# A change to a kernel

A Trainium2 kernel in Tile. Each change is traced through the code before it is run; then its result is given, and at the end why.

## The inputs

From the reference program:

~~~python
D_MODEL = 1024
BATCH = 1
SEQ = 512
DEPTH = 1
N_META = 16
GRID_W = 64
Q_BLOCK = 128
ROPE_THETA = 10000.0
MLA_HEADS = 4
Q_LORA = 256
KV_LORA = 128
NOPE_DIM = 128
ROPE_DIM = 64
V_DIM = 128
QK_DIM = NOPE_DIM + ROPE_DIM
GQA_HEADS = 4
GQA_KV_HEADS = 2
GQA_DIM = 128
AXIAL_HALF = GQA_DIM // 2
MLA_WIDTH = MLA_HEADS * V_DIM
GQA_WIDTH = GQA_HEADS * GQA_DIM
MIX_WIDTH = MLA_WIDTH + GQA_WIDTH
IN_SPLITS = (Q_LORA, KV_LORA, ROPE_DIM, GQA_HEADS * GQA_DIM, GQA_KV_HEADS * GQA_DIM, GQA_KV_HEADS * GQA_DIM)
IN_COLS = sum(IN_SPLITS)
IN_OFFSETS = tuple(int(o) for o in np.cumsum(IN_SPLITS)[:-1])
N_EXPERTS = 32
TOP_K = 4
D_FF = D_MODEL
SWIGLU_LIMIT = 7.0
SWIGLU_ALPHA = 1.702
RMS_EPS = 1e-6
LN_EPS = 1e-5
DEEPNORM_ALPHA = (2.0 * DEPTH) ** 0.25
DEEPNORM_BETA = (8.0 * DEPTH) ** -0.25
CHUNK = 64
N_PREV_CHUNKS = 8
BAND = (N_PREV_CHUNKS + 1) * CHUNK
HEAD_DIM = 64
H_A = 8
H_B = 4
V_DIM_B = 2 * HEAD_DIM
W_A = H_A * HEAD_DIM
QK_B = H_B * 2 * HEAD_DIM
REL_CLIP = 128
def setup_inputs(seed=0):
    out = dict(first_inputs(seed))
    for name, value in second_inputs(seed + 1).items():
        if name != "x":
            out[name + "_2"] = value
    return out
def setup_inputs(seed=0):
    import zlib
    import numpy as np
    out = dict(_drawn_inputs(seed))
    spreads = {}
    factors = {'b_router': 3.862,
     'b_gate_up': 8.0,
     'b_down': 5.836,
     'b_gate_2': 6.491,
     'rel_bias_2': 3.876,
     'lambda_q1_2': 8.0,
     'lambda_k1_2': 8.0,
     'lambda_q2_2': 64.0,
     'lambda_k2_2': 51.616,
     'subln_g_2': 5.459,
     'ln1_b_2': 2.712,
     'ln2_b_2': 2.797}
    for name, (base, spread) in spreads.items():
        noise = np.random.default_rng([zlib.crc32(name.encode()), seed]).standard_normal(out[name].shape)
        drawn = base * np.exp(spread * noise) if base else spread * noise
        out[name] = __import__('jax').numpy.asarray(drawn.astype(out[name].dtype))
    for name, factor in factors.items():
        out[name] = (out[name] * factor).astype(out[name].dtype)
    return out
~~~

## The kernel

This version passes the check below. Parts that the changes do not touch are left out, as marked.

~~~python
from contextlib import ExitStack
import numpy as np
import concourse.bass as bass
import concourse.tile as tile
from concourse import mybir
from concourse._compat import with_exitstack
F32 = mybir.dt.float32
F32R = mybir.dt.float32r
BF16 = mybir.dt.bfloat16
I32 = mybir.dt.int32
U32 = mybir.dt.uint32
AF = mybir.ActivationFunctionType
# ... lines 13 to 16 left out
P = 128
D = 1024
S = 512
NT = S // P
NM = 16
L = S + NM
KD = D // P
# ... lines 24 to 39 left out
def _constants():
    parts = {}
    p = np.arange(P)
    parts["tri"] = (p[:, None] < p[None, :]).astype(np.float32)
    mk = np.zeros((P, S), np.float32)
    mk[:64, S - 64:] = NEG
    parts["mask"] = mk
    parts["iota"] = np.broadcast_to(np.arange(P, dtype=np.float32), (P, P))
    t = np.arange(NT)[None, :, None] * P + p[:, None, None]
    parts["pid"] = (t * 4 + np.arange(4)[None, None, :] - BIG).reshape(P, 16)
    parts["pm"] = (p % NE).astype(np.float32)[:, None]
    parts["inv2"] = np.broadcast_to(np.float32(500000.0) ** (-np.arange(0, 16, 2, dtype=np.float32) / np.float32(16)), (P, 8))
# ... lines 52 to 57 left out
    meta = np.broadcast_to(np.minimum(p, NM - 1)[:, None], (P, 1))
    pos = np.concatenate([tok + NM, meta], 1)
# ... lines 60 to 64 left out
    parts["c1"], parts["s1"] = c1.reshape(P, -1), s1.reshape(P, -1)
    parts["ca"] = np.concatenate([cr, cc], -1).reshape(P, -1)
    parts["sa"] = np.concatenate([sr, sc], -1).reshape(P, -1)
    off, o = {}, 0
    for k, v in parts.items():
        off[k] = (o, v.shape[1])
        o += v.shape[1]
    return np.ascontiguousarray(np.concatenate([v.astype(np.float32) for v in parts.values()], 1)), off
_CST, _OFF = _constants()
_LONG = _OFF["c1"][0]
class Stream:
    def __init__(self, tc):
# ... lines 77 to 84 left out
        self.n_dma = self.n_split = self.n_got = self.n_free = 0
# ... lines 86 to 88 left out
        self.hl_pools[key], self.hl_of[key] = (pool, n), []
    def add(self, src, a, b):
        self.src.append(src)
        self.shape.append((a, b))
    def _oldest(self, pools, of, done, j):
        best = None
        for key, (_, n) in pools.items():
            if key and j >= self.tail:
                continue
            last = of[key][-n] if len(of[key]) >= n else -1
            if last < done and (best is None or last < best[0]):
                best = (last, key)
        return best and best[1]
    def _raw_key(self):
        if self.n_dma >= min(len(self.src), self.limit):
            return None
        return self._oldest(self.raw_pools, self.raw_of, self.n_split, self.n_dma)
    def _hl_key(self):
        if self.n_split >= len(self.src) or self.n_split >= self.n_dma and self._raw_key() is None:
            return None
        return self._oldest(self.hl_pools, self.hl_of, self.n_free, self.n_split)
    def dma(self, n=1 << 30):
        while self.n_dma < n:
            key = self._raw_key()
            if key is None:
                return
            j = self.n_dma
            a, b = self.shape[j]
            pool, bufs = self.raw_pools[key]
            t = pool.tile([P, CH], F32, tag="raw", bufs=bufs, name="raw")
            s = self.src[j]
            if callable(s):
                s = s()
            d = t[:, :a * b].rearrange("p (a b) -> p a b", a=a)
            if isinstance(s, list):
                w = b // len(s)
                for i, x in enumerate(s):
                    self.nc.sync.dma_start(out=d[:, :, i * w:(i + 1) * w], in_=x)
            elif j in self.halves:
                for i in range(2):
                    self.nc.sync.dma_start(out=d[:, i * a // 2:(i + 1) * a // 2], in_=s[:, i * a // 2:(i + 1) * a // 2])
            else:
                self.nc.sync.dma_start(out=d, in_=s)
            self.raw[j] = t
            self.raw_of[key].append(j)
            self.n_dma += 1
    def split(self, n=1 << 30, ahead=True):
        while self.n_split < n and self._hl_key() is not None:
            for _ in self.split_steps(1):
                pass
            if ahead:
                self.dma()
    def split_steps(self, m, lows=None):
        nc = self.nc
        j = self.n_split
        self.dma(j + 1)
        key = self._hl_key()
        pool, bufs = self.hl_pools[key]
        a, b = self.shape[j]
        t = self.raw.pop(j)
        hi = pool.tile([P, CH], F32R, tag="whi", bufs=bufs, name="whi")
        lo = pool.tile([P, CH], F32R, tag="wlo", bufs=bufs, name="wlo")
        w = a * b // m
        for i in range(m):
            sl = slice(i * w, (i + 1) * w)
            nc.scalar.activation(out=hi[:, sl], in_=t[:, sl], func=AF.Copy)
            eng = lows[i] if lows else nc.gpsimd if j in self.on_pool else nc.vector
            eng.tensor_tensor(out=lo[:, sl], in0=t[:, sl], in1=hi[:, sl].bitcast(F32), op=ALU.subtract)
            if i == m - 1:
                self.hl[j] = (hi, lo)
                self.hl_of[key].append(j)
                self.n_split += 1
            yield
    def get(self, keep=0, n=1 << 30):
        j = self.n_got
        self.n_free = j - keep
        self.split(max(j + 1, n))
        assert self.n_split > j
        a, b = self.shape[j]
        hi, lo = self.hl.pop(j)
        self.n_got += 1
        return (hi[:, :a * b].rearrange("p (a b) -> p a b", a=a),
                lo[:, :a * b].rearrange("p (a b) -> p a b", a=a))
    def release(self):
        self.n_free = max(self.n_free + 1, 0)
        self.split()
def bcast_rows(ap, n, offset=0):
    return bass.AP(tensor=ap.tensor, offset=ap.offset + offset, ap=[[0, P], [1, n]])
@with_exitstack
def tile_kernel(ctx: ExitStack, tc: tile.TileContext, a, out, cst):
    nc = tc.nc
    ctx.enter_context(tc.manual_schedule())
    def open_pool(stack, name, **kw):
        kw.setdefault("reuse_waits", "tile")
        return stack.enter_context(tc.tile_pool(name=name, bufs=kw.pop("bufs", 1), **kw))
    keep = open_pool(ctx, "keep")
    main = open_pool(ctx, "main")
    small = open_pool(ctx, "small", bufs=6)
    ps_ = ExitStack()
    ps = [None]
    dram = ctx.enter_context(tc.tile_pool(name="dram", bufs=1, space=DRAM))
    def bank(name="b"):
        return ps[0].tile([P, 512], F32, tag="b", bufs=3, name=name)
    def xbank(name="x"):
        return ps[0].tile([P, 512], F32, tag="x", bufs=1, name=name)
    def dbank(name="s"):
        return ps[0].tile([P, 2, 512], F32, tag="s", bufs=2, name=name)
    h_d = dram.tile([S, D], F32, name="h_d")
    h1_d = dram.tile([S, D], F32, name="h1_d")
    pairs_d = dram.tile([S * 4, D], F32, name="pairs_d")
    x1_d = dram.tile([S, D], F32, name="x1_d")
    r2_d = dram.tile([8, 640], F32, name="r2_d")
    st = Stream(tc)
    st.open_raw(0, main, NBUF_RAW)
    st.open_hl(0, main, NBUF_HL)
    def add_rows(w, r0, r1, c0, c1, kt=None):
        n = (r1 - r0) // P
        kt = kt or n
        for k in range(0, n, kt):
            src = w[r0 + k * P:r0 + (k + kt) * P, c0:c1].rearrange("(k p) c -> p k c", p=P)
            st.add(src, kt, c1 - c0)
    w_in = a["w_in"][0]
    for c0, c1 in ((0, 448), (960, 1472), (448, 960)):
        add_rows(w_in, 0, D, c0, c1, 4)
    w_o = a["w_o"][0]
    for c in range(2):
        add_rows(w_o, 512, 1024, c * 512, c * 512 + 512)
    add_rows(a["w_q_b"][0], 0, 256, 0, 768)
    add_rows(a["w_kv_b"][0], 0, 128, 0, 1024)
    for c in range(2):
        add_rows(w_o, 0, 512, c * 512, c * 512 + 512)
    def add_expert(stream, e):
        for c in range(2):
            for k in range(0, KD, 2):
                def gu(c=c, k=k):
                    w = a["w_gate_up"][0, bass.ds(e(), 1)] if callable(e) else a["w_gate_up"][0, e:e + 1]
                    return w[:, k * P:(k + 2) * P, c * 1024:(c + 1) * 1024].rearrange("o (k p) f -> p (o k) f", p=P)
                stream.add(gu, 2, 1024)
        for k in range(0, KD, 2):
            def dn(k=k):
                w = a["w_down"][0, bass.ds(e(), 1)] if callable(e) else a["w_down"][0, e:e + 1]
                return w[:, k * P:(k + 2) * P].rearrange("o (k p) f -> p (o k) f", p=P)
            stream.add(dn, 2, 1024)
    st.halves.update((0, 1))
    st.on_pool.update(j for j in range(2, len(st.src)) if j != 3)
    order_reg = {}
    def in_place(v):
        if v not in order_reg:
            order_reg[v] = nc.values_load(ordi[0:1, v:v + 1], engines=[mybir.EngineType.SP], min_val=0, max_val=NE - 1)
        return order_reg[v]
    st.on_pool.update(len(st.src) + j for j in (5, 9))
    for v in range(NE):
        if v == FIRST:
            st.limit = len(st.src)
        add_expert(st, v if v < FIRST else (lambda v=v: in_place(v)))
        st.on_pool.update(range(len(st.src) - 12, len(st.src)) if v == PAIR else [len(st.src) - 2])
    n_moe = len(st.src)
    st.tail = n_moe
    w2 = a["w_in_2"][0]
    add_rows(w2, 0, D, 1024, 1536, 4)
    n2 = len(st.src)
    for j in range(4):
        st.add([w2[:, c + j * P:c + (j + 1) * P].rearrange("(k p) c -> p k c", p=P) for c in (0, 512)], KD, 2 * P)
    for h in range(4):
        for k in range(2):
            st.add([w2[k * 512:(k + 1) * 512, c + h * P:c + (h + 1) * P].rearrange("(k p) c -> p k c", p=P) for c in (1536, 2048, 2560)], 4, 3 * P)
# ... lines 255 to 286 left out
    ident = keep.tile([P, P], F32, name="ident")
# ... lines 288 to 295 left out
    def evac_split(src, hi, lo):
        nc.scalar.activation(out=hi, in_=src, func=AF.Copy)
        nc.vector.tensor_tensor(out=lo, in0=src, in1=hi.bitcast(F32), op=ALU.subtract)
    def evac_split_scale(src, hi, lo, g):
        nc.scalar.activation(out=hi, in_=src, func=AF.Copy, scale=g)
        nc.vector.scalar_tensor_tensor(out=lo, in0=src, scalar=g, in1=hi.bitcast(F32), op0=ALU.mult, op1=ALU.subtract)
    def transposes(dst, src_cols, n):
        for j, s in enumerate(src_cols):
            nc.tensor.transpose(dst[:, j, :n], s, ident[:n, :n])
# ... lines 305 to 311 left out
    def ln_steps(x, g, b, dst, n=P, eps=1e-5, stats=None, add=None, cut=1, halves=False):
        stt = small.tile([P, 2, 6], F32, tag="bnst", name="bnst") if stats is None else stats
        mv = small.tile([P, 2], F32, tag="bnmv", name="bnmv")
        rs = small.tile([P, 1], F32, tag="bnrs", name="bnrs")
        for j in range(2 if stats is None else 0):
# ... lines 317 to 320 left out
        for c in range(cut):
            sl = (slice(None), slice(c * D // cut, (c + 1) * D // cut))
            nc.vector.scalar_tensor_tensor(out=x[sl], in0=x[sl], scalar=mv[:n, 0:1], in1=g[:n][sl], op0=ALU.subtract, op1=ALU.mult)
            if add:
                nc.scalar.mul(x[sl], x[sl], rs[:n])
                yield
# ... lines 327 to 329 left out
            if halves:
                yield
# ... lines 332 to 362 left out
    xs.append(z34.rearrange("p a b -> p (a b)"))
# ... lines 364 to 366 left out
    st.dma(1)
    nc.sync.dma_start(out=xs[1], in_=a["x"][0, P:2 * P])
    st.dma(2)
    nc.sync.dma_start(out=xs[2], in_=a["x"][0, 2 * P:3 * P])
    st.dma(3)
    nc.sync.dma_start(out=xs[3], in_=a["x"][0, 3 * P:4 * P])
    nc.sync.dma_start(out=xs[4][:NM], in_=a["meta_tokens"])
    from concourse.masks import make_identity
    make_identity(nc, ident)
# ... lines 376 to 384 left out
    def h_norm(i):
        n = P if i < NT else NM
# ... lines 387 to 392 left out
    def h_turn(i):
        n = P if i < NT else NM
# ... lines 395 to 402 left out
    def project(i, acc, c0, w, chunk, ks, passes=(0, 1, 2)):
        n = P if i < NT else NM
# ... lines 405 to 411 left out
    def project_z(i):
        n = P if i < NT else NM
# ... lines 414 to 428 left out
        nc.scalar.activation(out=z0[i][:n, lo:448], in_=acc[:n, lo:448], func=AF.Copy)
# ... lines 430 to 436 left out
    steps = st.split_steps(2, (nc.vector, nc.gpsimd))
    next(steps)
# ... lines 439 to 442 left out
    for _ in st.split_steps(2, (nc.gpsimd, nc.gpsimd)):
        pass
    st.dma()
# ... lines 446 to 488 left out
    def latent_rows():
        ss = [small.tile([P, 2], F32, tag="ss2", name="ss2") for _ in range(5)]
        for i in range(5):
            n, z = (P if i < NT else NM), z0[i]
# ... lines 493 to 496 left out
        for i in range(5):
            n, lo = (P, 0) if i < NT else (NM, 1)
            nc.vector.tensor_scalar(out=ss[i][:n, lo:], in0=ss[i][:n, lo:], scalar1=1e-6, scalar2=None, op0=ALU.add)
            pow_mhalf(ss[i][:n, lo:], n, 2 - lo)
        yield
        for i in range(5):
            n, z = (P if i < NT else NM), z0[i]
            rope_rows(z[:n, 384:448].unsqueeze(1), c1[:n, i], s1[:n, i], 1, 64, z[:n, 448:512], pz, n)
            nc.scalar.activation(out=z[:n, 384:448], in_=z[:n, 448:512], func=AF.Copy)
        for i in range(5):
            n, z = (P if i < NT else NM), z0[i]
# ... lines 508 to 510 left out
    def latent_turn(i):
        n, z = (P if i < NT else NM), z0[i]
        k0 = 0 if i < NT else 2
        b = four(tbank())
        for k in range(k0, 4):
            nc.tensor.transpose(b[:, k, :n], z[:n, k * P:(k + 1) * P], ident[:n, :n])
        sl = (slice(None), slice(0, 2), slice(i * P, i * P + n))
        if i < NT:
            evac_split(b[:, :2, :n], qa[:, 0][sl], qa[:, 1][sl])
        evac_split(b[:, 2:, :n], mT_h[sl], mT_l[sl])
    rot = {}
    def qk_rows(i, acc, H, tab, key):
        n = P if i < NT else NM
        r = (pz if key == "k" else gqp).tile([P, H * P], F32, tag="rot" + key, bufs=5 if key == "k" else 2, name="rot" + key)
        sq = pz.tile([P, 512], F32, tag="sq", name="sq")
        ss = small.tile([P, 4], F32, tag="ss", name="ss")
        rope_rows(acc[:n, :H * P].rearrange("p (h w) -> p h w", h=H), tab[:n, 0, i], tab[:n, 1, i], H, P, r[:n, :H * P], pz, n,
                  lambda: nc.scalar.activation(out=sq[:n, :H * P], in_=acc[:n, :H * P], func=AF.Square))
        nc.vector.tensor_reduce(out=ss[:n, :H], in_=sq[:n, :H * P].rearrange("p (h d) -> p h d", h=H), axis=AX.X, op=ALU.add)
        nc.vector.tensor_scalar(out=ss[:n, :H], in0=ss[:n, :H], scalar1=1.0 / P, scalar2=1e-6, op0=ALU.mult, op1=ALU.add)
        pow_mhalf(ss[:n, :H], n, H)
        rot[key, i] = r
        def finish():
            for h in range(H):
                v = r[:n, h * P:(h + 1) * P]
                nc.scalar.mul(v, v, ss[:n, h:h + 1])
            yield
        return finish()
    def q_turn(i):
        b = four(bank("tr") if ps[0] else tbank())
        r = rot["q", i]
        transposes(b, [r[:, h * P:(h + 1) * P] for h in range(4)], P)
        sl = slice(i * P, (i + 1) * P)
        evac_split(b, qT_h[:, :, sl], qT_l[:, :, sl])
    def k_turn(h):
        b = four(tbank())
        transposes(b, [rot["k", i][:, h * P:(h + 1) * P] for i in range(NT)], P)
        evac_split(flat(b), kT_h[:, h, :S], kT_l[:, h, :S])
        if h:
            b = tbank()
            for h in range(2):
                nc.tensor.transpose(b[:, h * NM:(h + 1) * NM], rot["k", NT][:NM, h * P:(h + 1) * P], ident[:NM, :NM])
            v = b[:, :2 * NM].rearrange("p (h n) -> p h n", h=2)
            evac_split(v, kT_h[:, :, S:], kT_l[:, :, S:])
    steps = latent_rows()
    next(steps)
    st.release()
    for i in range(2, 5):
        project_kv(i, LO)
    axial_tables(0)
    for _ in steps:
        pass
    ckv = st.get(n=5)
    axial_tables(1)
    st.split(6)
    late = []
    for i in range(5):
        n = P if i < NT else NM
        project_kv(i, HI)
        evac_split(accs[i][:n, 256:512], v_h[:n, i], v_l[:n, i])
        latent_turn(i)
        late.append(qk_rows(i, accs[i], 2, tk, "k"))
    for f in late:
        next(f)
    c0, c1_ = st.get(n=6), st.get(keep=1, n=6)
    late = {}
    def q_rows(i):
        late[i] = qk_rows(i, accs[i], 4, tq, "q")
    def q_finish(i):
        next(late.pop(i))
    for i in range(NT):
        accs[i] = psz.tile([P, 512], F32, tag="zk", bufs=4, name="zq")
        project(i, accs[i], 0, 512, c0, LO)
        if i == 1:
            k_turn(0)
        if i == 2:
            k_turn(1)
        if i > 1:
            q_turn(i - 2)
        if i:
            q_finish(i - 1)
        project(i, accs[i], 0, 512, c1_, HI)
        q_rows(i)
    sa_.close()
# ... lines 595 to 601 stand in the diff
        def scores(j):
            s = dbank("sc")
            terms = s_terms(*units[j])
            for c in range(2):
                o = s[:, c, :L // 2]
                sl = slice(c * (L // 2), (c + 1) * (L // 2))
                for m, (lh, ll, rh, rl) in enumerate(terms):
                    mm3(o, lh, ll, rh[:, sl], rl[:, sl], m == 0, m == len(terms) - 1)
            return s[:, :, :L // 2]
        def exps(j, sv):
            mx = small.tile([P, 1], F32, tag="mx", name="mx")
            nc.vector.tensor_reduce(out=mx, in_=sv, axis=AX.XY, op=ALU.max, negate=True)
            pr = pool.tile([P, L], F32, tag="pr", bufs=4, name="pr")
            den = small.tile([P, 1], F32, tag="den", name="den")
            nc.scalar.activation(out=pr.rearrange("p (a b) -> p a b", a=2), in_=sv, func=AF.Exp, bias=mx, accum_out=den)
            probs[j] = (pr, den)
        def norm(j):
            pr, den = probs[j]
            nc.vector.reciprocal(out=den, in_=den)
            nc.vector.tensor_scalar(out=pr, in0=pr, scalar1=den, scalar2=None, op0=ALU.mult)
        def turn(j):
            u = j % 2
            if u == 0:
                pt[0] = pool.tile([P, NT + 1, 2, P], F32R, tag="pth", bufs=2, name="pth")
                pt[1] = pool.tile([P, NT + 1, 2, P], F32R, tag="ptl", bufs=2, name="ptl")
# ... lines 627 to 647 stand in the diff
            if t % 2 == 0:
                return
            m = (j // 2) % 2
            if m == 0:
                oacc[0] = bank("oT")
            o = oacc[0][:, m * 2 * P:(m + 1) * 2 * P]
            for k in range(NT + 1):
                n = P if k < NT else NM
                vh, vl = v_of(h, k, n)
                ph, pl = (pt[i][:n, k].rearrange("p u n -> p (u n)") for i in range(2))
                mm3(o, vh, vl, ph, pl, k == 0, k == NT)
            if m:
                late.append(finish(order[j // 2 - 1:j // 2 + 1], oacc[0]))
        late = []
        for j in range(N + 3):
            if first and j in first:
                first[j]()
            sv = scores(j) if j < N else None
            got = turn(j - 2) if 0 <= j - 2 < N else None
            if sv is not None:
                exps(j, sv)
            if 0 <= j - 1 < N:
                norm(j - 1)
            if got:
                low(j - 2, *got)
            if 0 <= j - 3:
                accum(j - 3)
# ... lines 675 to 680 stand in the diff
    def finisher(pool, oT_h, oT_l, sqs, g0):
        started = set()
        def finish(pairs, o):
            (h0, p0), (h1, _) = pairs
            parts = []
            for (h, p), w in (((h0, 0), S),) if h0 == h1 else (((h0, p0), S // 2), ((h1, p0), S // 2)):
                sl = slice(p * w, (p + 1) * w)
                so = slice(0, w) if h == h0 else slice(w, S)
                parts.append((o[:, so], oT_h[:, h, sl], oT_l[:, h, sl], go[:, g0 + h:g0 + h + 1]))
            for src, hi, lo, g in parts:
                nc.scalar.activation(out=hi, in_=src, func=AF.Copy, scale=g)
            sq = pool.tile([P, S], F32, tag="sqo", name="sqo")
            nc.scalar.activation(out=sq, in_=o, func=AF.Square)
            yield 1
            for src, hi, lo, g in parts:
                nc.vector.scalar_tensor_tensor(out=lo, in0=src, scalar=g, in1=hi.bitcast(F32), op0=ALU.mult, op1=ALU.subtract)
            if h0 == h1:
                dst, terms = sqs, [sq]
            else:
                dst, terms = sqs[:, p0 * S // 2:(p0 + 1) * S // 2], [sq[:, :S // 2], sq[:, S // 2:]]
            new = not started & {p for _, p in pairs}
            started.update(p for _, p in pairs)
            terms = terms if new else [dst] + terms
            if len(terms) == 1:
                nc.scalar.copy(dst, terms[0])
            else:
                nc.vector.tensor_tensor(out=dst, in0=terms[0], in1=terms[1], op=ALU.add)
            for x in terms[2:]:
                nc.vector.tensor_tensor(out=dst, in0=dst, in1=x, op=ALU.add)
        return finish
    def token_rms(sqs):
        b = bank("ssq")
        for t in range(NT):
            nc.tensor.matmul(b[:, 2 * t:2 * t + 2], sqs[:, t * P:(t + 1) * P], ones, start=True, stop=True)
        r = small.tile([P, NT], F32, tag="trms", name="trms")
        nc.vector.tensor_scalar(out=r, in0=b[:, :2 * NT].rearrange("p (t u) -> p t u", u=2)[:, :, 0], scalar1=1.0 / 512, scalar2=1e-6, op0=ALU.mult, op1=ALU.add)
        pow_mhalf(r, P, NT)
        return r
    pb_ = ExitStack()
    pb = open_pool(pb_, "pb")
    oT_h = pb.tile([P, 4, S], F32R, name="oTg_h")
    oT_l = pb.tile([P, 4, S], F32R, name="oTg_l")
    sqs = pb.tile([P, S], F32, name="sqs_g")
    res = [pb.tile([P, D], F32, tag="resg", bufs=4, name="resg") for _ in range(NT)]
    for t in range(NT):
        nc.sync.dma_start(out=res[t], in_=h_d[t * P:(t + 1) * P])
    def g_terms(h, t):
        sl = slice(t * P, (t + 1) * P)
        return [(qT_h[:, h, sl], qT_l[:, h, sl], kT_h[:, h // 2], kT_l[:, h // 2])]
    def g_v(h, kt, n):
        sl = (slice(0, n), kt, slice((h // 2) * P, (h // 2 + 1) * P))
        return v_h[sl], v_l[sl]
    gp = {}
    def g_proj(c, t, ks):
        if (c, 0) not in gp:
            s0, s1_ = dbank(), dbank()
            for u, o in enumerate((s0[:, 0], s1_[:, 0], s0[:, 1], s1_[:, 1])):
                gp[c, u] = o
            gp["w"] = st.get(n=9)
        wh, wl = gp["w"]
# ... lines 741 to 750 stand in the diff
            g_proj(c, t, range(4) if c or t > 1 else (3,))
            if c == 0 and t == 0:
                rg = token_rms(sqs)
                for u in range(NT):
                    nc.scalar.mul(res[u], res[u], ALPHA)
                st.split()
            rs = res[t][:, c * 512:(c + 1) * 512]
            nc.vector.scalar_tensor_tensor(out=rs, in0=gp[c, t], scalar=rg[:, t:t + 1], in1=rs, op0=ALU.mult, op1=ALU.add)
            if c:
                nc.gpsimd.dma_start(out=h_d[t * P:(t + 1) * P], in_=res[t])
    pb_.close()
    gq.close()
    SM = float(192 ** -0.5)
    mo = open_pool(b1, "mo")
    oT_l = mo.tile([P, 4, S], F32R, name="oTm_l")
    sqs = mo.tile([P, S], F32, name="sqs_m")
    pm_ = ExitStack()
    pm = open_pool(pm_, "pm")
    mq_h = pm.tile([P, 4, S], F32R, name="mq_h")
    mq_l = pm.tile([P, 4, S], F32R, name="mq_l")
    mk_h = pm.tile([P, 4, L], F32R, name="mk_h")
    mk_l = pm.tile([P, 4, L], F32R, name="mk_l")
    mr_h = pm.tile([P, 2, S], F32R, name="mr_h")
    mr_l = pm.tile([P, 2, S], F32R, name="mr_l")
    mv_h = pm.tile([P, 5, S], F32R, name="mv_h")
    mv_l = pm.tile([P, 5, S], F32R, name="mv_l")
    def evac_scaled(src, hi, lo, s):
        nc.scalar.activation(out=hi, in_=src, func=AF.Copy, scale=s)
        nc.vector.scalar_tensor_tensor(out=lo, in0=src, scalar=s, in1=hi.bitcast(F32), op0=ALU.mult, op1=ALU.subtract)
    pr_ = ExitStack()
    pr0 = open_pool(pr_, "pr0")
    wh, wl = st.get()
    wh4 = wh.rearrange("p k (h c) -> p k h c", h=4)
    wl4 = wl.rearrange("p k (h c) -> p k h c", h=4)
    qrot = []
    for t in range(NT):
        b = bank("qr")[:, :256].rearrange("p (h c) -> p h c", h=4)
        for k in range(2):
            sl = (slice(None), k, slice(t * P, (t + 1) * P))
            mm3(b, qa[:, 0][sl], qa[:, 1][sl], wh4[:, k, :, P:], wl4[:, k, :, P:], k == 0, k == 1)
        r = pr0.tile([P, 256], F32, tag="qrot", bufs=4, name="qrot")
        rope_rows(b, c1[:, t], s1[:, t], 4, 64, r, pr0)
        qrot.append(r)
        h = t
        b = bank("qn")
        for k in range(2):
            mm3(b, wh4[:, k, h, :P], wl4[:, k, h, :P], qa[:, 0, k], qa[:, 1, k], k == 0, k == 1)
        evac_scaled(b, mq_h[:, h], mq_l[:, h], SM)
    wh, wl = st.get()
    wh4 = wh[:, 0].rearrange("p (h c) -> p h c", h=4)
    wl4 = wl[:, 0].rearrange("p (h c) -> p h c", h=4)
    for j in range(2):
        b = dbank("kn")
        for u in range(2):
            h = 2 * j + u
            mm3(b[:, u], wh4[:, h, :P], wl4[:, h, :P], mT_h[:, 0, :S], mT_l[:, 0, :S], True, True)
        evac_split(b, mk_h[:, 2 * j:2 * j + 2, :S], mk_l[:, 2 * j:2 * j + 2, :S])
    bm = xbank("knm")
    for h in range(4):
        mm3(bm[:, h * NM:(h + 1) * NM], wh4[:, h, :P], wl4[:, h, :P], mT_h[:, 0, S:], mT_l[:, 0, S:], True, True)
    evac_split(bm[:, :4 * NM].rearrange("p (h n) -> p h n", h=4), mk_h[:, :, S:], mk_l[:, :, S:])
    for j in range(2):
        b = four(bank("tr"))
        transposes(b, [qrot[t][:, j * P:(j + 1) * P] for t in range(NT)], P)
        evac_scaled(flat(b), mr_h[:, j], mr_l[:, j], SM)
    pr_.close()
    pm2 = open_pool(pm_, "pm2")
    for i in (0, 2, 4):
        b = dbank("vm") if i < NT else bank("vm").unsqueeze(1)
        for u in range(2 if i < NT else 1):
            n = P if i < NT else NM
            sl = (slice(None), 0, slice((i + u) * P, (i + u) * P + n))
            mm3(b[:n, u].rearrange("p (h c) -> p h c", h=4), mT_h[sl], mT_l[sl], wh4[:, :, P:], wl4[:, :, P:], True, True)
        e = min(i + 2, 5)
        evac_split(b[:n, :e - i], mv_h[:n, i:e], mv_l[:n, i:e])
    def m_terms(h, t):
        sl = slice(t * P, (t + 1) * P)
        pr = slice(64 * (h % 2), 64 * (h % 2) + 64)
        return [(mr_h[pr, h // 2, sl], mr_l[pr, h // 2, sl], mT_h[pr, 1], mT_l[pr, 1]),
                (mq_h[:, h, sl], mq_l[:, h, sl], mk_h[:, h], mk_l[:, h])]
# ... lines 831 to 841 left out
    def early_proj(c):
        if c == 0:
            first_acc.append(dbank("op"))
        chunks.append(st.get(keep=c))
        m_proj(first_acc[0], 0, (c,), range(3))
    attention(pm2, [(h, p) for h in range(4) for p in range(2)], m_terms, m_v, finisher(pm2, oT_h, oT_l, sqs, 0),
# ... lines 848 to 883 left out
    for h in range(2):
        nc.gpsimd.memset(islo[h * 64 + NE:h * 64 + 2 * NE], -1.0)
        for i in range(2):
            pr = slice(h * 64 + i * NE, h * 64 + (i + 1) * NE)
            nc.sync.dma_start(out=bw[pr, :1024], in_=a["b_gate_up"][0][:, h * 1024:(h + 1) * 1024])
            nc.sync.dma_start(out=bw[pr, 1024:], in_=a["b_down"][0][:, h * 512:(h + 1) * 512])
    def expert_biases():
        odd = bw[:, :1024].rearrange("p (f u) -> p f u", u=2)[:, :, 1]
        nc.scalar.activation(out=odd, in_=odd, func=AF.Identity, bias=ones[:, 0:1])
        nc.scalar.activation(out=bstk, in_=bw, func=AF.Copy, scale=islo)
        nc.gpsimd.tensor_tensor(out=bstk, in0=bw, in1=bstk.bitcast(F32), op=ALU.add)
    st.open_raw(1, xr, 2)
    st.dma()
# ... lines 897 to 924 left out
    def turn_h1(t):
        r = res[t]
        h1T[t] = pd.tile([P, KD, P], F32, tag="h1T", bufs=2, name="h1T")
        for j in range(2):
            b = four(bank("trh"))
            transposes(b, [r[:, (4 * j + k) * P:(4 * j + k + 1) * P] for k in range(4)], P)
            nc.scalar.activation(out=h1T[t][:, 4 * j:4 * j + 4], in_=b, func=AF.Copy)
# ... lines 932 to 955 left out
    def gates(t):
# ... lines 957 to 960 left out
        nc.gpsimd.tensor_tensor(out=glo[:, t], in0=ex[:, t], in1=ghi[:, t].bitcast(F32), op=ALU.subtract)
# ... lines 962 to 1026 left out
    st.dma()
    def further_slots():
# ... lines 1029 to 1048 left out
        yield
        baser = rt.tile([P, NE], F32, name="baser")
        nc.vector.tensor_tensor(out=baser, in0=inc, in1=novr, op=ALU.subtract)
# ... lines 1052 to 1061 left out
        yield
# ... lines 1063 to 1068 left out
        yield
        order = rt.tile([P, NE], F32, name="order")
        sxf = rt.tile([P, NE], F32, name="sxf")
        nc.vector.tensor_copy(out=sxf, in_=sidx[:, :NE])
        nc.vector.tensor_copy(out=order, in_=iota[:, :NE])
        for tb in (order, sxf, gate[:, :NE]):
# ... lines 1075 to 1083 left out
            yield
        nc.vector.tensor_copy(out=sidx[:, FIRST:NE], in_=sxf[:, FIRST:])
        nc.vector.tensor_scalar(out=gidx[:, FIRST:NE], in0=sidx[:, FIRST:NE], scalar1=2, scalar2=None, op0=ALU.logical_shift_right)
        nc.vector.tensor_copy(out=ordi, in_=order[0:1])
        nc.vector.tensor_scalar(out=sel[:, FIRST:], in0=order[:, FIRST:], scalar1=pm, scalar2=None, op0=ALU.is_equal)
        yield
# ... lines 1090 to 1103 left out
        yield
# ... lines 1105 to 1109 left out
        yield
        for t in range(NT):
            sl = slice(4 * t, 4 * t + 4)
            nc.vector.tensor_tensor(out=soh[:, sl], in0=iota.unsqueeze(1).to_broadcast([P, 4, P]), in1=slot[:, sl].unsqueeze(2).to_broadcast([P, 4, P]), op=ALU.is_equal)
            if t % 2:
                yield
# ... lines 1116 to 1123 left out
        yield
# ... lines 1125 to 1128 left out
    def block2_constants():
# ... lines 1130 to 1139 left out
        for _ in range(12):
            yield
# ... lines 1142 to 1150 left out
        nc.vector.tensor_scalar(out=rnd, in0=rnd, scalar1=MAGIC, scalar2=None, op0=ALU.subtract)
# ... lines 1152 to 1154 left out
        yield
# ... lines 1156 to 1159 left out
        yield
# ... lines 1161 to 1166 left out
        nc.vector.tensor_tensor(out=lam, in0=le[:, 0:1], in1=le[:, 1:2], op=ALU.subtract)
# ... lines 1168 to 1181 left out
    def bias(acc, half, c, s):
        for n in range(2):
            pr = slice(half[n] * 64, half[n] * 64 + 64)
            nc.tensor.matmul(acc[:, n], s[pr].to_broadcast([64, P]), bstk[pr, c[n]:c[n] + 512], start=True, stop=False)
# ... lines 1186 to 1210 left out
    def expert(xs, get, s, cols, mid, aside=lambda: None, late=lambda: None):
# ... lines 1212 to 1222 left out
        for c in range(2):
            accs = sums("gu", (c, c), (0, 512))
            for q in range(4):
                while len(xs) < len(cols):
                    xs.append(mid())
# ... lines 1228 to 1233 left out
            for u in T:
                if (u, c) == (1, 1):
                    ats.append([pe.tile([P, KD, P], F32R, tag=tag, bufs=2, name="at") for tag in ("xh", "xl")])
# ... lines 1237 to 1248 left out
        for u, (gcol, scol) in enumerate(cols):
            ob = pe.tile([P, D], F32, tag="ob", bufs=2, name="ob")
            nc.scalar.activation(out=ob.rearrange("p (a f) -> p a f", a=2), in_=accs(u), func=AF.Copy, scale=gcol)
# ... lines 1252 to 1270 left out
    st.release()
    st.release()
# ... lines 1273 to 1276 left out
    def aside():
        if more.gi_frame is None:
            if v > 8:
                next(consts2, 0)
            return
        if next(more, 0) == 0:
# ... lines 1283 to 1288 left out
    def combine_loads():
        two = [xr.tile([P, 2, D], F32, tag="raw", bufs=2, name="h1r") for _ in range(2)]
        for i in range(2):
            nc.sync.dma_start(out=two[i][:, 0], in_=h1_d[i * P:(i + 1) * P])
            nc.sync.dma_start(out=two[i][:, 1], in_=bcast_rows(a["ln2_b" if i else "ln2_g"], D))
            hrs.append(two[i][:, 0])
            gb2.append(two[i][:, 1])
    xt = [None]
    for v in range(NE):
        mine, xs = xs, []
        def mid():
# ... lines 1300 to 1302 left out
            if x:
                xs.append(x)
# ... lines 1305 to 1340 left out
    def load_pairs(t):
        src = pairs_d[t * 4 * P:(t + 1) * 4 * P].rearrange("(p k) d -> p k d", k=4)
        prs.append([])
# ... lines 1344 to 1351 left out
    def load_h1(t):
        hrs.append(pc.tile([P, D], F32, tag="h1r", bufs=2, name="h1r"))
# ... lines 1354 to 1356 left out
    def adds(t):
        hr, pr = hrs[t], prs[t]
        if t == 0:
            nc.scalar.mul(hr, hr, ALPHA)
            for k in range(3):
                add(hr, hr, pr[k])
            return
        add(pr[0], pr[0], pr[1], nc.gpsimd)
        add(pr[2], pr[2], pr[3], nc.gpsimd)
        nc.vector.scalar_tensor_tensor(out=hr, in0=hr, scalar=ALPHA, in1=pr[0], op0=ALU.mult, op1=ALU.add)
# ... lines 1367 to 1392 left out
    def project_v(t):
        to_xT(hrs[t], t)
        accs.append(bk("p" if t % 2 else "o"))
# ... lines 1396 to 1399 left out
    for t in range(NT):
# ... lines 1401 to 1403 left out
        if t == NT - 3:
            st.limit = 1 << 30
            st.dma()
# ... lines 1407 to 1409 left out
        if t == NT - 2:
            st.split(st.n_split + 1)
# ... lines 1412 to 1420 left out
    pt_ = open_pool(t_, "pt")
# ... lines 1422 to 1426 left out
    def evac_q(b, q):
        nc.scalar.activation(out=q[0], in_=b, func=AF.Copy, scale=0.125)
        nc.vector.scalar_tensor_tensor(out=q[1], in0=b, scalar=0.125, in1=q[0].bitcast(F32), op0=ALU.mult, op1=ALU.subtract)
    def proj_a(j):
        wh, wl = st.get()
        for u in range(2):
            b = bk("p")
            for k in range(KD):
                mm3(b, wh[:, k, u * P:(u + 1) * P], wl[:, k, u * P:(u + 1) * P], xT[0][:, k], xT[1][:, k], k == 0, k == KD - 1)
                if k < KD - 1:
                    yield
# ... lines 1438 to 1442 left out
            yield
    vb = {}
    rows_b = {}
    def proj_b(h):
        chunks = [st.get(), st.get(keep=1)]
        rows = rows_b[h] = []
        for t in range(NT):
            b = bk("p")
            sl = slice(t * P, (t + 1) * P)
            for k in range(KD):
                wh, wl = chunks[k // 4]
                mm3(b[:, :384], xT[0][:, k, sl], xT[1][:, k, sl], wh[:, k % 4], wl[:, k % 4], k == 0, k == KD - 1)
                if k == 3 and t == NT - 1:
                    st.release()
                if k % 2:
                    yield
            r = pt_.tile([P, 256], F32, tag="rb", bufs=5, name="rb")
            nc.scalar.activation(out=r, in_=b[:, :256], func=AF.Copy)
# ... lines 1461 to 1470 left out
            nc.gpsimd.tensor_tensor(out=t1, in0=m[:, 0], in1=m[:, 1], op=ALU.subtract)
            nc.gpsimd.tensor_tensor(out=t2, in0=m[:, 2], in1=m[:, 3], op=ALU.add)
            rows.append(r)
            if t == 0 and h:
                yield from turn_b(h - 1)
    def turn_b(h):
        rows = rows_b.pop(h)
        for u in range(2):
# ... lines 1479 to 1485 left out
            yield
        done.add(("b", h))
    def scores(q, off, t):
        W = (t + 1) * P
        pr = slice(off, off + 64)
        sl = slice(t * P, (t + 1) * P)
        s = bk("s")
        mm3(s[:, :W], q[0][pr, sl], q[1][pr, sl], q[2][pr, :W], q[3][pr, :W], True, True)
# ... lines 1494 to 1535 left out
    def turn(u):
        _, h, t = u
        e = state.pop(("w", u))
        if t % 2 == 0:
            state["pt"] = [pt_.tile([P, t + 2, 2, P], F32R, tag=f"pt{t}{i}", bufs=1, name="pt") for i in range(2)]
        b = four(bk("t"))
        for k in range(t + 1):
            nc.tensor.transpose(b[:, k], e[:, k * P:(k + 1) * P], ident)
        pt = state["pt"]
        nc.scalar.activation(out=pt[0][:, :t + 1, t % 2], in_=b[:, :t + 1], func=AF.Copy)
        state["pt", u] = pt
        return b
    def low(u, b):
        _, h, t = u
        pt = state["pt", u]
        nc.vector.tensor_tensor(out=pt[1][:, :t + 1, t % 2], in0=b[:, :t + 1], in1=pt[0][:, :t + 1, t % 2].bitcast(F32), op=ALU.subtract)
    def a_out(u):
        _, h, t = u
        pt = state.pop(("pt", u))
# ... lines 1555 to 1560 left out
        for k in range(t + 1):
            c = 1 if k == t else 0
            mm3(o[:, (t - 1 + c) * P:(t + 1) * P], va[0][:, k, js], va[1][:, k, js],
                pt[0][:, k, c:].rearrange("p u n -> p (u n)"), pt[1][:, k, c:].rearrange("p u n -> p (u n)"), k == 0, k == t)
        if t == NT - 1:
            pr = slice(64 * (h % 2), 64 * (h % 2) + 64)
            evac_split(o[pr], oa[pr, 0, h // 2], oa[pr, 1, h // 2])
    def b_out(u):
        _, h, t = u
        pt = state.pop(("pt", u))
        o = bk("o")
        for k in range(t + 1):
            mm3(o[:, :P], pt[0][:, k, t % 2], pt[1][:, k, t % 2], vb[h][0][:, k], vb[h][1][:, k], k == 0, k == t)
# ... lines 1574 to 1600 left out
    def fillers():
        for p in range(1, 4):
            yield from proj_a(p)
            done.add(("a", p))
        for h in range(4):
            yield from proj_b(h)
        gates = early_gates()
        for _ in range(4):
            next(gates)
            yield
        yield from turn_b(3)
        yield from gates
    early = []
    def early_gates():
        for tag in "ps":
            wh, wl = st.get(n=0)
            while tag == "s" and "last" not in state:
                yield
            for u in range(2):
                b = bk(tag)
                early.append(b)
                for k in range(KD):
                    gate_step(b, wh, wl, u, k)
                    yield
# ... lines 1625 to 1627 left out
    def run_fill(n):
        for _ in range(n):
            next(fill, None)
    def is_b(j):
        return 0 <= j < N and units[j][0] == "b"
    for j in range(N + 6):
# ... lines 1634 to 1636 left out
        if j == N + 3:
            st.split(st.n_split + 1)
        n_fill = 3 if j >= 44 else 5 - j % 2 if j >= 31 else 3 if j % 4 == 0 or j > 28 else 2
        if u:
            kind, h, t = u
            key = (kind, h if kind == "b" else h // 2)
            while key not in done and key != ("a", 0):
                next(fill)
# ... lines 1645 to 1662 left out
        if is_b(j - 5):
            if ob_ is None:
# ... lines 1665 to 1673 left out
    for grp in range(2):
        sig = {}
        for br_ in range(2):
            for cc in range(2):
                first = (grp, br_) == (0, 0)
                wh, wl = (None, None) if first else st.get()
                for u in range(2):
                    j = grp * 4 + cc * 2 + u
                    b = early[2 * cc + u] if first else bk("to"[u] if br_ + grp == 1 else "sp"[u])
                    for k in range(0 if first else KD):
# ... lines 1684 to 1709 left out
    def add_ln(x, first, done, last=False):
        cut = [2 if done and last and t == NT - 1 else 1 for t in range(NT)]
        stats = [small.tile([P, 2 * cut[t], 6], F32, tag=f"st{cut[t]}", bufs=4, name="st4") for t in range(NT)] if done else None
        for c in range(2):
            chunks = [st.get(), st.get(keep=1)]
            for t in range(NT):
                w = 512 // cut[t]
                for i in range(cut[t]):
# ... lines 1718 to 1722 left out
                    nc.vector.scalar_tensor_tensor(out=r, in0=r, scalar=ALPHA if first else 1.0, in1=acc[:, sl], op0=ALU.mult, op1=ALU.add)
# ... lines 1724 to 1756 left out
    for qd in range(4):
        for cc in range(4):
            wh, wl = st.get()
            bs = [bk("t" if u else "o") for u in range(2)]
            if qd == 0 and cc == 0:
# ... lines 1762 to 1765 left out
                parts = slice(3 * P, S)
            else:
                parts = slice(0, S)
            for u in range(2):
                j = 2 * cc + u
                ff1(bs[u], wh, wl, u, parts)
# ... lines 1772 to 1785 left out
def kernel(**inputs):
    import concourse.bacc as _bacc
    from concourse.bass_utils import run_bass_kernel_spmd as _run
# ... lines 1789 to 1801 left out
~~~

## The check

Each version is built for the chip and then run in the instruction-level simulator with its race detector on. The run must end, and the outputs must be finite and agree with the reference within bounds. A version can fail by a data race, a semaphore race, a deadlock, NaN or inf, wrong values, a read of memory that it has not written, or a refusal by the build. The simulator fills memory that was never written with NaN and refuses most reads of bytes that still belong to an earlier tile. Tile gives a tile its slot at its first write; tiles of one tag take their slots in the order in which the code first writes them, while other ready work may be reordered; a deadlock over slots is found when the kernel is built.

## Change 1, to the kernel above

~~~diff
--- before.py
+++ after.py
@@ -595,7 +595,7 @@
     zr_.close()
     psz_.close()
     ps[0] = open_pool(ps_, "ps", space=PSUM)
-    def attention(pool, order, s_terms, v_of, finish, first=None):
+    def attention(pool, order, s_terms, v_of, finish, first=None, after=lambda: None):
         units = [(h, 2 * p + u) for h, p in order for u in range(2)]
         N = len(units)
         probs, oacc, pt, pts = {}, {}, {}, {}
@@ -627,21 +627,21 @@
                 pt[2] = xbank("ptm")
             b = four(bank("pt"))
             pr, _ = probs.pop(j)
+            nc.tensor.transpose(pt[2][:NM, u * P:(u + 1) * P], pr[:, S:], ident)
             for k in range(NT):
                 nc.tensor.transpose(b[:, k], pr[:, k * P:(k + 1) * P], ident)
-            nc.tensor.transpose(pt[2][:NM, u * P:(u + 1) * P], pr[:, S:], ident)
-            nc.scalar.activation(out=pt[0][:, :NT, u], in_=b, func=AF.Copy)
             m = pt[2][:NM, :2 * P].rearrange("p (u n) -> p u n", u=2)
             if u:
                 nc.scalar.activation(out=pt[0][:NM, NT], in_=m, func=AF.Copy)
+            nc.scalar.activation(out=pt[0][:, :NT, u], in_=b, func=AF.Copy)
             pts[j] = (pt[0], pt[1])
             return b, m
         def low(j, b, m):
             u = j % 2
             pt = pts[j]
-            nc.vector.tensor_tensor(out=pt[1][:, :NT, u], in0=b, in1=pt[0][:, :NT, u].bitcast(F32), op=ALU.subtract)
             if u:
                 nc.vector.tensor_tensor(out=pt[1][:NM, NT], in0=m, in1=pt[0][:NM, NT].bitcast(F32), op=ALU.subtract)
+            nc.vector.tensor_tensor(out=pt[1][:, :NT, u], in0=b, in1=pt[0][:, :NT, u].bitcast(F32), op=ALU.subtract)
         def accum(j):
             h, t = units[j]
             pt = pts.pop(j)
@@ -675,6 +675,7 @@
             for g in list(late):
                 if next(g, 0) == 0:
                     late.remove(g)
+            after()
         for g in late:
             for _ in g:
                 pass
@@ -741,10 +742,18 @@
         for k in ks:
             sl = (slice(None), k, slice(t * P, (t + 1) * P))
             mm3(gp[c, t], oT_h[sl], oT_l[sl], wh[:, k], wl[:, k], k == 0, k == 3)
+    def g_splits():
+        j = 0
+        while True:
+            if j in (8, 11):
+                st.n_free = max(st.n_free + 1, 0)
+            if j >= 5:
+                st.split(st.n_split + 1)
+            yield
+            j += 1
     g_order = [(0, 0), (1, 0), (0, 1), (1, 1)] + [(h, p) for h in (2, 3) for p in range(2)]
     attention(pb, g_order, g_terms, g_v, finisher(pb, oT_h, oT_l, sqs, 4),
-              {2: lambda: q_turn(2), 3: lambda: q_finish(3), 4: lambda: q_turn(3), 5: st.split, 8: st.release, 11: st.release,
-               18: lambda: g_proj(0, 0, range(3))})
+              {2: lambda: q_turn(2), 3: lambda: q_finish(3), 4: lambda: q_turn(3), 18: lambda: g_proj(0, 0, range(3))}, g_splits().__next__)
     g_proj(0, 1, range(3))
     for c in range(2):
         for t in range(NT):
~~~

### Trace

1. The diff, in order.
 - `attention` gains `after=lambda: None`.
 - `turn`: the transpose into `pt[2]` (tag "x", bufs=1) moves ahead of the four into `b` (tag "b", bufs=3). The ScalarE copy of `m` moves ahead of the copy of `b`.
 - `low`: the VectorE subtract for row block NT moves ahead of the one for blocks 0..3.
 - `after()` runs at the end of each trip over `j`.
 - `g_splits` is new. It touches `st.n_free`, `st.split`, tags "whi", "wlo" and "raw". Entries 5, 8 and 11 leave `first`, and `g_splits().__next__` is passed as `after`.

2. The call form. `g_order` has 8 pairs, so `units` has 16 entries, N = 16, and `for j in range(N + 3)` makes 19 trips, 0..18. `after()` stands at the indentation of `for g in list(late):`, inside that loop, so it is called 19 times. `g_splits` holds `while True`, so `__next__` never raises StopIteration. Its `j` is its own local, and it rises after each yield: call number 0 sees 0, call 18 sees 18. The MLA call supplies no value in its printed line, and the default does nothing. The rest of that call is left out, but the new parameter is last and cannot shift earlier arguments.

3. Transpose order, u = 0. Does the moved transpose write `pt[2]` before it is bound, or read freed data? `pt[2] = xbank("ptm")` stands above `b = four(bank("pt"))`, and `pr, _ = probs.pop(j)` is directly above the new position. The operand `pr[:, S:]` is [128, 16] and the output is [16, 128] at columns 0..127 of the x bank. `pr` was written by the Exp and scaled by `norm(j)` one trip before. Every name and byte has its writer before the read.

4. Transpose order, u = 1. It writes columns 128..255 of the same x bank. The first reader of `m` is the ScalarE copy under `if u:`, which covers columns 0..255. Both halves are written: one in the previous trip's `turn`, one just before in PE order. `m` is built at u = 0 too, but nothing reads it there. The PSUM page of the Trainium skill says that a `first_mm` clears bits and not data, so the second transpose leaves the first half's values standing; nothing here accumulates.

5. A slot cycle on tag "x"? It has one slot, and PE now needs it before the four `b` transposes. Take trip j = 4: `turn(2)` first writes a new x tile. The earlier tile belongs to units 0 and 1; its last readers are the ScalarE copy in `turn(1)` and the VectorE subtract in `low(1)`, both issued in trip 3. What must those wait for? `low(1)` needs the ScalarE copy, which needs PE transposes of trip 3. On VectorE, ahead of `low(1)` stand the reduce for scores 3 and `norm(2)`. Scores 3 precede `turn(1)` on PE, and `norm(2)` needs Exp 2. None waits for PE work of trip 4. In trip 4 the new wait follows `scores(4)` on PE, so `exps(4)` is fed either way. No cycle. The same holds at j = 16, where `turn(14)` waits on `low(13)` of trip 15.

6. Tag "b", three slots. Does the order of first writes change among its tiles? The only "b" tile in `turn` is `pt`; `oT` is taken in `accum`, later in the trip, and `q_turn` takes "tr" before it. The sequence is the same, since the moved write belongs to another tag. The `b` readers are the ScalarE copy in `turn` and the subtract in `low`, both still issued in that trip. Closed.

7. The first writes of "pth" and "ptl" (bufs=2). At u = 0 the `if u:` copy is skipped, so `pt[0][:, :NT, 0]` is still the first write; in `low` likewise `pt[1][:, :NT, 0]`. At u = 1 both tiles already own slots. The swapped writes touch disjoint blocks: NT against 0..3. In `low`, `pt[0][:NM, NT]` is written by the `turn` copy of the same trip before it is read. `accum` at odd t reads blocks 0..3 for both u and block NT on 16 partitions, and all were written by `low` one trip earlier. Values are unchanged.

8. PSUM collisions. Can ScalarE read x while PE writes it? At u = 1 the copy of `m` is issued after the PE write, and PE's next write to x is two trips on, in a new tile that waits for the old one's readers. ScalarE now reads x while PE may write `b`, but those are two tiles in different banks, as two live PSUM tiles never share a bank. ScalarE `m` copy and VectorE `m` subtract are ordered through `pt[0]`. Closed.

9. Stream indices. The six w_in chunks are 0..5, `w_o` rows 512..1024 are 6 and 7, `w_q_b` is 8, `w_kv_b` is 9. Before this attention `st.get(n=6)` and `st.get(keep=1, n=6)` leave n_got = 6 and n_free = 5 - 1 = 4. NBUF_HL is left out; call it n. With one main pool, chunk c can be split when c - n < n_free.
 - Old: at trip 5, all c <= n+3; at 8, n_free = 5; at 11, n_free = 6, all c <= n+5.
 - New: one chunk per hook from call 5, n_free 5 at call 8 and 6 at call 11.
 With n = 3: chunk 6 at hook 5, none at 6 and 7, chunk 7 at 8, chunk 8 at 11. Calls 11..17 give seven more chances, all before `first[18]`.

10. Does `g_proj(0, 0, range(3))` at the start of trip 18 find its chunk? `get(n=9)` sets n_free = 6, calls `split(max(7, 9))` and asserts `n_split > 6`. Chunk 6 is split by hook 5 or inside `get` itself. The assert holds as before.

11. Are slots of live chunks reused? n_free = 6 lets go of chunks 4 and 5 only. Their readers are the `project` calls before `sa_.close()`, issued earlier on PE. Chunks 6 and up stay protected. Hook 18 sees n_free = 6 still, so it cannot pass c <= n+5 either, and n_got = 7 is not overrun.

12. Neighbours of the moved splits. `st.split(st.n_split + 1)` issues a ScalarE copy and the low on GpSimd, as `on_pool` holds chunks 2 to 11 except 3. Operands are SBUF, so the GpSimd rule on PSUM is met. Each needs a raw DMA on sync already issued, and `self.dma()` takes a raw slot only when `last < n_split`, so its reader has been issued. No queue waits on later work. `res` loads from `h_d` were issued before the attention, so they stay ahead.

13. Weighing. The riskiest new access is the x-bank write placed first on PE; it closes on `low(j-3)` being issued in the previous trip, ahead of anything needing the present one. The paced splits reach the same n_free of 6 before `g_proj`. Left-out lines hold NBUF_HL and the MLA arguments, and nothing printed turns on them. The forecast is that the version runs to the end with the same values.

Verdict before the run: it passes the check (chance of passing: 93 in 100).

### Result

The version passed the check.

## Why change 1 passed

A near version read memory that it had not written, or went out of bounds:

~~~text
RuntimeError: Attempt to read data for sbuf tensor qT_l_101 (id: 28) accessed memory that's uninitialized
~~~

From that version to this one:

~~~diff
--- before.py
+++ after.py
@@ -170,11 +170,4 @@
         return (hi[:, :a * b].rearrange("p (a b) -> p a b", a=a),
                 lo[:, :a * b].rearrange("p (a b) -> p a b", a=a))
-    def trickle(self, m):
-        while True:
-            if self._hl_key() is None:
-                yield
-            else:
-                yield from self.split_steps(m)
-                self.dma()
     def release(self):
         self.n_free = max(self.n_free + 1, 0)
@@ -750,13 +743,16 @@
             sl = (slice(None), k, slice(t * P, (t + 1) * P))
             mm3(gp[c, t], oT_h[sl], oT_l[sl], wh[:, k], wl[:, k], k == 0, k == 3)
-    started = []
-    parts = st.trickle(1)
-    def freed():
-        st.n_free = max(st.n_free + 1, 0)
+    def g_splits():
+        j = 0
+        while True:
+            if j in (8, 11):
+                st.n_free = max(st.n_free + 1, 0)
+            if j >= 5:
+                st.split(st.n_split + 1)
+            yield
+            j += 1
     g_order = [(0, 0), (1, 0), (0, 1), (1, 1)] + [(h, p) for h in (2, 3) for p in range(2)]
     attention(pb, g_order, g_terms, g_v, finisher(pb, oT_h, oT_l, sqs, 4),
-              {2: lambda: q_turn(2), 3: lambda: q_finish(3), 4: lambda: q_turn(3), 4: lambda: started.append(1),
-               6: lambda: freed(), 8: lambda: freed(),
-               18: lambda: g_proj(0, 0, range(3))}, lambda: started and next(parts))
+              {2: lambda: q_turn(2), 3: lambda: q_finish(3), 4: lambda: q_turn(3), 18: lambda: g_proj(0, 0, range(3))}, g_splits().__next__)
     g_proj(0, 1, range(3))
     for c in range(2):
~~~

The riskiest point is the hook dictionary handed to `attention`, because three of its entries finish the query operand that `g_terms` reads. The new version keeps `2: lambda: q_turn(2), 3: lambda: q_finish(3), 4: lambda: q_turn(3)`, each under its own key, and moves the splitting into `g_splits().__next__`.

With `g_order`, units 0 to 5 are (0,0), (0,1), (1,0), (1,1), (0,2), (0,3). Token block 2 is first read by `scores(4)` and block 3 by `scores(5)`. `q_turn(2)` runs in trip 2 and `q_turn(3)` at the start of trip 4, so both come first.

The near version wrote key 4 twice: `4: lambda: q_turn(3), 4: lambda: started.append(1)`. Python keeps the later value, so `q_turn(3)` was never called and columns 384..511 of `qT_h` and `qT_l` stayed unwritten. Its message names `qT_l_101` as uninitialized. The read is likely the one in `scores(5)`; the message gives no instruction.

The deciding rule comes from the code: a repeated dictionary key drops the earlier hook. The paced splits keep the old final `n_free` of 6, and `g_proj` still calls `st.get(n=9)`.

On a chip. No chip run of this version is shown, and a pass in the simulator leaves that open.

The trace in hindsight. The forecast was right. Steps 9 to 11 closed the splits and steps 3 to 5 the moved transpose. No step checked that `q_turn(2)`, `q_finish(3)` and `q_turn(3)` keep separate keys and precede `scores(4)` and `scores(5)`.

Step 8 is false in "PE's next write to x is two trips on": `turn(1)` is in trip 3 and `turn(2)` in trip 4, one trip on, as step 5 has it. Step 7 is false in "all were written by `low` one trip earlier": for u = 0 `low` ran two trips before `accum`, and `turn` wrote the high parts. Neither alters the order. Step 9 assumed n = 3 for the left-out NBUF_HL; its bound holds for any n. The pass settles the doubt over a slot cycle on "x", since a deadlock over slots is found when the kernel is built.

To carry over. When hooks in a dictionary keyed by trip number are edited, check that no key occurs twice and that each hook which writes an operand still runs before the first trip that reads it.
